# A change to a kernel

A Trainium2 kernel in Tile for eight cores. Each change is traced through the code before it is run; then its result is given, and at the end why.

## The reference

~~~python
import jax, jax.numpy as jnp
from jax import lax
import numpy as np
D_MODEL = 1024
BATCH = 1
SEQ = 1024
DEPTH = 1
D_RNN = D_MODEL
RG_HEADS = 4
RG_BLOCK = D_RNN // RG_HEADS
RG_C = 8.0
CONV4_WIDTH = 4
D_CONV = D_MODEL
CONV3_WIDTH = 3
D_FF = ((8 * D_MODEL + 3 * 256 - 1) // (3 * 256)) * 256
PLE_DIM = 256
EPS = 1e-6
IN_SPLITS = (D_RNN, D_RNN, D_CONV, D_CONV, D_CONV, D_MODEL, D_MODEL)
W_IN = sum(IN_SPLITS)
IN_OFFSETS = tuple(int(v) for v in np.cumsum(IN_SPLITS)[:-1])
kernel_name = "hybrid_rglru_shortconv_block"
def rmsnorm(x, g):
    xf = x.astype(jnp.float32)
    y = xf * lax.rsqrt(jnp.mean(xf * xf, axis=-1, keepdims=True) + EPS)
    return (y * g.astype(jnp.float32)).astype(x.dtype)
def causal_depthwise_conv(x, w):
    k_w = w.shape[0]
    t = x.shape[1]
    xp = jnp.pad(x, ((0, 0), (k_w - 1, 0), (0, 0)))
    y = xp[:, 0:t] * w[0]
    for k in range(1, k_w):
        y = y + xp[:, k:k + t] * w[k]
    return y
def block_diag_linear(x, w, b):
    bsz, t, _ = x.shape
    xh = x.reshape(bsz, t, RG_HEADS, RG_BLOCK)
    y = jnp.einsum("bthi,hij->bthj", xh, w) + b
    return y.reshape(bsz, t, RG_HEADS * RG_BLOCK)
def rg_lru(x, w_r, b_r, w_i, b_i, lam):
    r = jax.nn.sigmoid(block_diag_linear(x, w_r, b_r).astype(jnp.float32))
    i = jax.nn.sigmoid(block_diag_linear(x, w_i, b_i).astype(jnp.float32))
    log_a = -RG_C * r * jax.nn.softplus(-lam.astype(jnp.float32))
    a = jnp.exp(log_a)
    mult = jnp.sqrt(-jnp.expm1(2.0 * log_a))
    u = mult * (i * x.astype(jnp.float32))
    def step(h, au):
        a_t, u_t = au
        h = a_t * h + u_t
        return h, h
    h0 = jnp.zeros((x.shape[0], x.shape[2]), jnp.float32)
    _, hs = lax.scan(step, h0, (jnp.swapaxes(a, 0, 1), jnp.swapaxes(u, 0, 1)))
    return jnp.swapaxes(hs, 0, 1).astype(x.dtype)
def hybrid_layer(x, p_i, g_mix, w_in, conv4_w, conv4_b, w_rg_r, b_rg_r, w_rg_i, b_rg_i,
                 lru_lambda, conv3_w, w_out, g_ffn, w_gate_up, w_down, g_ple, w_ple_gate, w_ple):
    h = rmsnorm(x, g_mix)
    z = h @ w_in
    rnn_x, rnn_y, conv_b, conv_c, conv_x, gate_rnn, gate_conv = jnp.split(z, IN_OFFSETS, axis=-1)
    rnn_x = causal_depthwise_conv(rnn_x, conv4_w) + conv4_b
    y_rnn = jax.nn.gelu(rnn_y) * rg_lru(rnn_x, w_rg_r, b_rg_r, w_rg_i, b_rg_i, lru_lambda)
    y_conv = conv_b * causal_depthwise_conv(conv_c * conv_x, conv3_w)
    merged = jax.nn.sigmoid(gate_rnn) * y_rnn + jax.nn.sigmoid(gate_conv) * y_conv
    x = x + merged @ w_out
    h = rmsnorm(x, g_ffn)
    g, u = jnp.split(h @ w_gate_up, 2, axis=-1)
    x = x + (jax.nn.silu(g) * u) @ w_down
    gate = jax.nn.sigmoid(rmsnorm(x, g_ple) @ w_ple_gate)
    x = x + gate * (p_i @ w_ple)
    return x
def setup_float32(seed: int = 0) -> dict:
    key = jax.random.key(0)
    ks = jax.random.split(key, 20)
    def nrm(k, shape, fan_in):
        return jax.random.normal(k, shape, jnp.float32) * (fan_in ** -0.5)
    def gain(k, shape):
        return 1.0 + 0.05 * jax.random.normal(k, shape, jnp.float32)
    def bias(k, shape):
        return 0.02 * jax.random.normal(k, shape, jnp.float32)
    x = jax.random.normal(ks[0], (BATCH, SEQ, D_MODEL), jnp.float32)
    p = jax.random.normal(ks[1], (DEPTH, BATCH, SEQ, PLE_DIM), jnp.float32)
    g_mix = gain(ks[2], (DEPTH, D_MODEL))
    w_in = nrm(ks[3], (DEPTH, D_MODEL, W_IN), D_MODEL)
    conv4_w = nrm(ks[4], (DEPTH, CONV4_WIDTH, D_RNN), CONV4_WIDTH)
    conv4_b = bias(ks[5], (DEPTH, D_RNN))
    w_rg_r = nrm(ks[6], (DEPTH, RG_HEADS, RG_BLOCK, RG_BLOCK), RG_BLOCK)
    b_rg_r = bias(ks[7], (DEPTH, RG_HEADS, RG_BLOCK))
    w_rg_i = nrm(ks[8], (DEPTH, RG_HEADS, RG_BLOCK, RG_BLOCK), RG_BLOCK)
    b_rg_i = bias(ks[9], (DEPTH, RG_HEADS, RG_BLOCK))
    a_c = jax.random.uniform(ks[10], (DEPTH, D_RNN), jnp.float32, minval=0.9, maxval=0.999)
    a0 = a_c ** (1.0 / RG_C)
    lru_lambda = jnp.log(a0) - jnp.log1p(-a0)
    conv3_w = nrm(ks[11], (DEPTH, CONV3_WIDTH, D_CONV), CONV3_WIDTH)
    w_out = nrm(ks[12], (DEPTH, D_MODEL, D_MODEL), D_MODEL)
    g_ffn = gain(ks[13], (DEPTH, D_MODEL))
    w_gate_up = nrm(ks[14], (DEPTH, D_MODEL, 2 * D_FF), D_MODEL)
    w_down = nrm(ks[15], (DEPTH, D_FF, D_MODEL), D_FF)
    g_ple = gain(ks[16], (DEPTH, D_MODEL))
    w_ple_gate = nrm(ks[17], (DEPTH, D_MODEL, D_MODEL), D_MODEL)
    w_ple = nrm(ks[18], (DEPTH, PLE_DIM, D_MODEL), PLE_DIM)
    g_final = gain(ks[19], (D_MODEL,))
    return {"x": x, "p": p, "g_mix": g_mix, "w_in": w_in, "conv4_w": conv4_w,
            "conv4_b": conv4_b, "w_rg_r": w_rg_r, "b_rg_r": b_rg_r, "w_rg_i": w_rg_i,
            "b_rg_i": b_rg_i, "lru_lambda": lru_lambda, "conv3_w": conv3_w, "w_out": w_out,
            "g_ffn": g_ffn, "w_gate_up": w_gate_up, "w_down": w_down, "g_ple": g_ple,
            "w_ple_gate": w_ple_gate, "w_ple": w_ple, "g_final": g_final}
def reference_float32(x, p, g_mix, w_in, conv4_w, conv4_b, w_rg_r, b_rg_r, w_rg_i, b_rg_i,
              lru_lambda, conv3_w, w_out, g_ffn, w_gate_up, w_down, g_ple, w_ple_gate,
              w_ple, g_final):
    for i in range(DEPTH):
        x = hybrid_layer(x, p[i], g_mix[i], w_in[i], conv4_w[i], conv4_b[i], w_rg_r[i],
                         b_rg_r[i], w_rg_i[i], b_rg_i[i], lru_lambda[i], conv3_w[i], w_out[i],
                         g_ffn[i], w_gate_up[i], w_down[i], g_ple[i], w_ple_gate[i], w_ple[i])
    return rmsnorm(x, g_final)
_drawn_inputs = setup_float32
def setup_float32(seed=0):
    import zlib
    import numpy as np
    out = dict(_drawn_inputs(seed))
    spreads = {}
    factors = {'b_rg_r': 62.554, 'b_rg_i': 38.711, 'g_ple': 7.587}
    for name, (base, spread) in spreads.items():
        noise = np.random.default_rng([zlib.crc32(name.encode()), seed]).standard_normal(out[name].shape)
        drawn = base * np.exp(spread * noise) if base else spread * noise
        out[name] = __import__('jax').numpy.asarray(drawn.astype(out[name].dtype))
    for name, factor in factors.items():
        out[name] = (out[name] * factor).astype(out[name].dtype)
    return out
def setup_inputs():
    return {k: jnp.asarray(v).astype(jnp.bfloat16) for k, v in setup_float32(0).items()}
def reference(**inputs):
    out = reference_float32(**{k: v.astype(jnp.float32) for k, v in inputs.items()})
    return jax.tree.map(lambda v: v.astype(jnp.bfloat16), out)
~~~

## The kernel

This version passes the check below. Lines that stand in the diff are not repeated here, as marked.

~~~python
from contextlib import ExitStack
from concourse import mybir, bass
from concourse.masks import make_identity
from concourse.libnrt import PhysicalAddress, get_dma_mask_from_physical, logical_to_physical_core_id
from concourse.replica_groups import get_hbm_peer
BF = mybir.dt.bfloat16
F32 = mybir.dt.float32
ALU = mybir.AluOpType
ACT = mybir.ActivationFunctionType
ET = mybir.EngineType
EPS = 1e-6
GROUPS = [list(range(8))]
HALF = 512
TOK = 64
FFH = 1408
CHUNKS = ((0, 512), (512, 512), (1024, 384))
def input_shard_spec():
    own = ("core_a", "core_b", "hbm")
    return {
        "w_rg_r": (None, None, None, "hbm"),
        "w_rg_i": (None, None, None, "hbm"),
# ... lines 22 to 27 stand in the diff
    }
def kernel(tc, ins, outs):
# ... lines 30 to 35 stand in the diff
        wpool = es.enter_context(tc.sbuf_pool(name="wts", bufs=1))
        spool = es.enter_context(tc.sbuf_pool(name="stream", bufs=2))
        psum = es.enter_context(tc.psum_pool(name="psum", bufs=1))
        es.enter_context(tc.manual_schedule(engines={ET.PE, ET.Activation, ET.SP, ET.DVE, ET.Pool}))
        def mm_tile(name):
            return psum.tile([128, 512], F32, name=name, tag="mm", bufs=4)
        def aux_tile(name):
            return psum.tile([128, 512], F32, name=name, tag="aux", bufs=2)
        def tp_f32(name):
            return psum.tile([128, 512], F32, name=name, tag="tp", bufs=2)
        def tp_tile(name, shape):
            return psum.tile(shape, BF, name=name, tag="tp", bufs=2)
        rowsA = cpool.tile([32, 128], BF, name="rowsA")
        dve.memset(rowsA[:], 0.0)
        rowsG = cpool.tile([8, 128], BF, name="rowsG")
        rowsC = cpool.tile([16, 128], BF, name="rowsC")
        dve.memset(rowsC[:], 0.0)
        expo = cpool.tile([128, 2], F32, name="expo")
        dve.memset(expo[:], -0.5)
        mone = cpool.tile([128, 1], F32, name="mone")
        dve.memset(mone[:], -1.0)
        ident = cpool.tile([128, 128], BF, name="ident")
        make_identity(nc, ident[:])
        pairs = {}
        for kf in (1, 4):
            pairs[kf] = cpool.tile([128, 128], F32, name=f"pair{kf}")
            dve.memset(pairs[kf][:], 0.0)
            for a in range(2):
# ... lines 64 to 71 stand in the diff
        def ld(out, in_, limit=896 * 1024, after=None):
            q = sp.dma_start(out=out, in_=in_)
            ahead = 0
            for other, size in reversed(queue):
                if ahead + size > limit:
                    tc.add_manual_dep(
                        q.ins, other.ins.name,
                        mybir.DependencyInfo(mybir.DependencyClass.Sync, mybir.DependencyReason.DATA),
                        reason="bound the loads in flight")
                    break
                ahead += size
            if after is not None:
                tc.add_manual_dep(
                    q.ins, after.ins.name,
                    mybir.DependencyInfo(mybir.DependencyClass.Sync, mybir.DependencyReason.DATA),
                    reason="let a broadcast go first")
            size = 2
            for n in out.shape:
                size *= n
            queue.append((q, size))
        x_ap = ins["x"][0]
        xt = p1.tile([128, 1024], BF, name="xt")
        for s in range(2):
            ld(xt[s * TOK:(s + 1) * TOK, :], x_ap[bass.ds(pid * TOK + s * HALF, TOK), :])
        act.dma_start(out=rowsG[:], in_=ins["g_mix"][0].rearrange("(k p) -> k p", p=128))
        act.dma_start(out=rowsA[8:9, :], in_=ins["lru_lambda"][:, :])
        pool.dma_start(out=rowsA[9:13, :], in_=ins["conv4_w"][0])
        pool.dma_start(out=rowsA[13:14, :], in_=ins["conv4_b"][:, :])
        pool.dma_start(out=rowsA[14:17, :], in_=ins["conv3_w"][0])
        pool.dma_start(out=rowsA[17:18, :], in_=ins["b_rg_r"][0])
        pool.dma_start(out=rowsA[18:19, :], in_=ins["b_rg_i"][0])
        win = {}
        w_in = ins["w_in"][0].rearrange("(k p) c -> p k c", p=128)
        def load_win(name, blk, idx, after=None):
            win[name] = p1.tile([128, 8, 128], BF, name="win_" + name)
            ld(win[name][:], w_in[:, :, bass.ds(idx * 128 + blk * 1024, 128)], after=after)
        xs = []
        def load_xs(s):
            t = cpool.tile([128, 512], BF, name=f"xs{s}")
            for c in range(2):
                ld(t[c * 64:(c + 1) * 64, :],
                   x_ap[bass.ds(pid * TOK + s * HALF, TOK), c * 512:(c + 1) * 512])
            xs.append(t)
        load_win("Xw", 0, pid)
        load_win("C", 3, pid)
        xbuf = p1.tile([128, 3 + 1024], BF, name="xbuf")
        vbuf = p1.tile([128, 2 + 1024], BF, name="vbuf")
        for t, n in ((xbuf, 3), (vbuf, 2)):
            dve.memset(t[:, 0:n], 0.0)
        hzero = cpool.tile([128, 1], F32, name="hzero")
        dve.memset(hzero[:], 0.0)
        hprev = [hzero[:]]
        def ft(name):
            return p1.tile([128, 512], F32, name=name, tag="f", bufs=5)
        def bt(name):
            return p1.tile([128, 512], BF, name=name, tag="b", bufs=7)
        colsA = cpool.tile([128, 32], F32, name="colsA")
        colsC = cpool.tile([128, 16], F32, name="colsC")
        def columns(rows, cols, n):
            t = tp_tile("tpr", [128, n])
            pe.transpose(t[:], rows[:], ident[0:n, 0:n])
            dve.tensor_copy(cols[:], t[:])
        lam = colsA[:, 8:9]
        w4 = [colsA[:, 9 + i:10 + i] for i in range(4)]
        b4 = colsA[:, 13:14]
        w3 = [colsA[:, 14 + i:15 + i] for i in range(3)]
        hb = cpool.tile([128, 2], F32, name="hb")
        gcol = {"g_ffn": colsC[:, 0:8].rearrange("p (c j) -> p j c", c=2),
                "g_ple": colsC[:, 8:16].rearrange("p (c j) -> p j c", c=2)}
        lt = cpool.tile([128, 8], F32, name="lt")
        l2 = cpool.tile([128, 4], F32, name="l2")
        cc = cpool.tile([128, 2], F32, name="cc")
        def decay():
            act.activation(lt[:, 1:2], lam, ACT.Abs)
            act.activation(lt[:, 2:3], lt[:, 1:2], ACT.Exp, scale=-1.0)
            pool.tensor_scalar(lt[:, 3:4], lt[:, 2:3], 1.0, None, op0=ALU.add)
            act.activation(lt[:, 4:5], lt[:, 3:4], ACT.Ln)
            pool.tensor_scalar(lt[:, 5:6], lt[:, 3:4], -1.0, 1e-30, op0=ALU.add, op1=ALU.max)
            pool.tensor_tensor(lt[:, 6:7], lt[:, 5:6], mone[:], op=ALU.pow)
            pool.tensor_tensor(l2[:, 0:1], lt[:, 4:5], lt[:, 6:7], op=ALU.mult)
            pool.tensor_scalar(l2[:, 1:2], lt[:, 3:4], 1.0, None, op0=ALU.is_equal)
            pool.tensor_tensor(l2[:, 0:1], l2[:, 0:1], l2[:, 1:2], op=ALU.add)
            pool.tensor_tensor(l2[:, 2:3], l2[:, 0:1], lt[:, 2:3], op=ALU.mult)
            pool.tensor_scalar(l2[:, 3:4], lam, -1.0, 0.0, op0=ALU.mult, op1=ALU.max)
            pool.tensor_tensor(lt[:, 7:8], l2[:, 2:3], l2[:, 3:4], op=ALU.add)
            pool.tensor_scalar(cc[:, 0:1], lt[:, 7:8], -4.0, None, op0=ALU.mult)
            pool.tensor_scalar(cc[:, 1:2], lt[:, 7:8], 4.0, None, op0=ALU.mult)
        xT = [[p1.tile([128, 8, 4, TOK], BF, name=f"xT{h}{hf}") for hf in range(2)] for h in range(2)]
        xh = [[p1.tile([128, 4, TOK], BF, name=f"xh{h}{hf}") for hf in range(2)] for h in range(2)]
        def block(h, name, hfs=(0, 1), ps=None):
            ps = mm_tile("ps" + name) if ps is None else ps
            for hf in hfs:
                for k in range(4):
                    pe.matmul(ps[:], win[name][:, hf * 4 + k, :], xT[h][hf][:, :, k, :],
                              start=(hf == 0 and k == 0), stop=(hf == 1 and k == 3))
            return ps
        def conv4(h):
            lo = h * 512
            b = xbuf
            a0 = ft("cva")
            dve.tensor_scalar(a0[:], b[:, lo:lo + 512], w4[0], b4, op0=ALU.mult, op1=ALU.add)
            for j in range(1, 4):
                a1 = ft("cvb") if j < 3 else p1.tile([128, 512], BF, name="xc", tag="xc", bufs=2)
                dve.scalar_tensor_tensor(a1[:], b[:, lo + j:lo + j + 512], w4[j], a0[:], op0=ALU.mult, op1=ALU.add)
                a0 = a1
            return a0
        def entered(buffers, stream, sems=1):
# ... lines 179 to 184 stand in the diff
            act.activation(scrap[:], hzero[:], func)
        def half(h, hook):
            lo = h * 512
            if h == 0:
                cx, co, rem, xco = first
            else:
                xco = p1.tile([128, 512], BF, name="xco", tag="xco", bufs=2)
                cx, co, (rem,) = entered([xco[:]], f"x{h}")
            if h == 0:
                ps, psC = block(h, "Xw", (0,)), block(h, "C", (0,))
                block(h, "Xw", (1,), ps)
            else:
                ps = block(h, "Xw")
# ... lines 198 to 208 stand in the diff
            cx.__exit__(None, None, None)
            hook("Xw")
            psC = block(h, "C") if h else block(h, "C", (1,), psC)
            cC = bt("cC")
            act.copy(cC[:], psC[:])
            hook("C")
            psX = block(h, "X3")
            dve.tensor_tensor(vbuf[:, 2 + lo:2 + lo + 512], cC[:], psX[:], op=ALU.mult)
            s0 = p1.tile([128, 512], F32, name="s0", tag="s0", bufs=1)
            pool.tensor_scalar(s0[:], vbuf[:, lo:lo + 512], w3[0], None, op0=ALU.mult)
            s1 = p1.tile([128, 512], F32, name="s1", tag="s1", bufs=1)
            pool.tensor_scalar(s1[:], vbuf[:, lo + 1:lo + 513], w3[1], None, op0=ALU.mult)
            s2 = p1.tile([128, 512], F32, name="s2", tag="s2", bufs=1)
            pool.tensor_scalar(s2[:], vbuf[:, lo + 2:lo + 514], w3[2], None, op0=ALU.mult)
            pool.tensor_tensor(s2[:], s2[:], s1[:], op=ALU.add)
# ... lines 224 to 230 stand in the diff
            hook("Y")
            preload(ACT.Exp)
            if h == 0:
                psB = block(h, "B")
            pg = []
            for gi in range(2):
                pr_ = aux_tile("rg")
                pe.matmul(pr_[:], wrg[:, gi, 0, :], xcw[:], start=True, stop=False)
                pg.append(pr_)
            for gi in range(2):
                pe.matmul(pg[gi][:], wrg[:, gi, 1, :], xco[:], start=False, stop=True)
            if h == 1:
                psB = block(h, "B")
            tr = ft("tr")
            act.activation(tr[:], pg[0][:], ACT.Tanh, bias=hb[:, 0:1], scale=0.5)
            a = p1.tile([128, 512], F32, name="a", tag="a", bufs=1)
            act.activation(a[:], tr[:], ACT.Exp, bias=cc[:, 0:1], scale=cc[:, 0:1])
            th = ft("th")
# ... lines 249 to 255 stand in the diff
            dve.scalar_tensor_tensor(m2[:], a2[:], 1.0, th[:], op0=ALU.add, op1=ALU.mult)
            mu = ft("mu")
            act.activation(mu[:], m2[:], ACT.Sqrt, scale=0.25)
            preload(ACT.Gelu_apprx_tanh)
            wi = ft("wi")
            dve.scalar_tensor_tensor(wi[:], ti[:], 1.0, xcw[:], op0=ALU.add, op1=ALU.mult)
            yc = bt("yc")
            dve.tensor_tensor(yc[:], s2[:], psB[:], op=ALU.mult)
            u = ft("u")
            dve.tensor_tensor(u[:], wi[:], mu[:], op=ALU.mult)
            hs = p1.tile([128, 512], F32, name="hs", tag="hs", bufs=1)
            dve.tensor_tensor_scan(hs[:], a[:], u[:], hprev[0], op0=ALU.mult, op1=ALU.add)
            if h == 0:
                hprev[0] = cpool.tile([128, 1], F32, name="hlast")[:]
                dve.tensor_copy(hprev[0], hs[:, 511:512])
            psR = block(h, "GR")
            tR = bt("tR")
            act.activation(tR[:], psR[:], ACT.Tanh, scale=0.5)
            hook("GR")
            psG = block(h, "GC")
            tG = bt("tG")
# ... lines 277 to 282 stand in the diff
            dve.scalar_tensor_tensor(e1[:], tR[:], 1.0, gh[:], op0=ALU.add, op1=ALU.mult)
            e2 = bt("e2")
            dve.scalar_tensor_tensor(e2[:], tG[:], 1.0, yc[:], op0=ALU.add, op1=ALU.mult)
            m = p1.tile([128, 512], BF, name="m", tag="m", bufs=2)
            dve.tensor_tensor(m[:], e1[:], e2[:], op=ALU.add)
            n = co.remote_dma_broadcast_einops(mT[:], m[:], remote_sem=rem,
                                               rearrange="R p (S t) -> S p R t", sizes=dict(S=8))
            co.wait_inc(rem, n, acquire=[mT[:]])
            cx.__exit__(None, None, None)
            mTs[h] = mT
        x1 = [spool.tile([128, 512], F32, name=f"x1_{s}", bufs=1) for s in range(2)]
# ... lines 294 to 315 stand in the diff
            for i, j in enumerate(js):
                pe.transpose(tp[:, i, :, :], src[:, j * 128:(j + 1) * 128], ident[:])
# ... lines 318 to 327 stand in the diff
                pe.matmul(ps[0:64, :ln], lhsT, ra, start=(i == 0), stop=(i == n - 1))
                pe.matmul(ps[64:128, :ln], lhsT, rb, start=(i == 0), stop=(i == n - 1))
        sums = {}
        def w_out_stage(s):
            ps = mm_tile("pso")
# ... lines 333 to 356 stand in the diff
            gu_mm(s, ci, 0)
# ... lines 358 to 387 stand in the diff
            act.activation(pps[s][:], ps[:], ACT.Copy, scale=0.5)
        def ple_q(s, sl):
            pool.tensor_tensor(x1[s][:, sl], x1[s][:, sl], pps[s][:, sl], op=ALU.add)
        psz = {}
        PIECES = (slice(0, 320), slice(320, 512))
        def ple_mm(s, f):
            psz[s, f] = mm_tile("psz")
            sl = PIECES[f]
            for k in range(8):
                for c in range(2):
                    pe.matmul(psz[s, f][c * 64:(c + 1) * 64, 0:sl.stop - sl.start], hTs[s][:, k % 4, k // 4, :],
                              wpg[:, k, c * 512 + sl.start:c * 512 + sl.stop], start=(k == 0), stop=(k == 7))
        fin = {0: [], 1: []}
        def ple_act(s, f):
            sl = PIECES[f]
            act.activation(tgs[s][:, sl], psz[s, f][:, 0:sl.stop - sl.start], ACT.Tanh, scale=r_[s])
        def ple_dve(s, f):
            sl = PIECES[f]
            tg = tgs[s][:, sl]
            dve.tensor_tensor(tg, tg, pps[s][:, sl], op=ALU.mult)
            dve.tensor_tensor(x1[s][:, sl], tg, x1[s][:, sl], op=ALU.add)
            sq = spool.tile([128, 512], BF, name="sqs", tag="sqs", bufs=1)
            st = late.tile([128, 1], F32, name=f"st{s}{f}")
# ... lines 411 to 417 stand in the diff
                    logical_to_physical_core_id(arm.logical - rank, node), node_id=node)
                co.remote_dma(ev[:, rank, :], obs[s][:], remote_sem=sems[rank // 4], pid=root.pnc,
                              routing_id=root.rid,
                              dma_engine_mask=get_dma_mask_from_physical(arm.pa.phys, root.phys))
                if rank:
                    for sem, n in ((sems[0], 4), (sems[1], 2)):
                        for i in range(n):
                            co.remote_sem_update(sem, pid=arm.pa.pnc, routing_id=arm.pa.rid, dma_engine_mask=0xFFFF)
# ... lines 426 to 432 stand in the diff
                    for g in range(2):
                        for c in range(2):
                            sp.dma_start(out=o_v[s, c][:, g * 4:(g + 1) * 4, :],
                                         in_=ev[c * 64:(c + 1) * 64, g * 4:(g + 1) * 4, :])
        warm = tp_tile("warm", [128, 128])
        preload(ACT.Exp)
        for i in range(52):
            pe.transpose(warm[:], ident[:], ident[:])
        xco0 = p1.tile([128, 512], BF, name="xco", tag="xco", bufs=2)
        cx0, co0, sems0 = entered([xco0[:]] + [xT[h][hf][:] for h in range(2) for hf in range(2)], "x0", sems=5)
        ms = p1.tile([128, 2], F32, name="ms")
        me = p1.tile([128, 1], F32, name="me0")
        rs = p1.tile([128, 1], F32, name="rs0")
        xn = p1.tile([128, 1024], BF, name="xn")
        act.activation(xn[:, 0:512], xt[:, 0:512], ACT.Square, scale=1.0 / 32, accum_out=ms[:, 0:1])
        dve.scalar_tensor_tensor(xn[:, 512:1024], xt[:, 512:1024], 1.0 / 1024, xt[:, 512:1024],
                                 op0=ALU.mult, op1=ALU.mult, accum_out=ms[:, 1:2])
        dve.scalar_tensor_tensor(me[:], ms[:, 0:1], EPS, ms[:, 1:2], op0=ALU.add, op1=ALU.add)
        pool.tensor_tensor(rs[:], me[:], expo[:, 0:1], op=ALU.pow)
        colsG = cpool.tile([128, 8], F32, name="colsG")
        colt = aux_tile("colt")[:].bitcast(BF)[:, 0:8]
        pe.transpose(colt, rowsG[:], ident[0:8, 0:8])
        dve.tensor_copy(colsG[:], colt)
        for i in range(6):
            pe.transpose(warm[:], ident[:], ident[:])
        tps = []
        for hf in range(2):
            cs = slice(hf * 512, (hf + 1) * 512)
            dve.tensor_scalar(xn[:, cs], xt[:, cs], rs[:], None, op0=ALU.mult)
            tps.append(psum.tile([128, 4, 2, TOK], BF, name="tpx", tag="mm", bufs=4))
            for kk in range(4):
                pe.transpose(tps[hf][:, kk, :, :], xn[:, cs.start + kk * 128:cs.start + (kk + 1) * 128], ident[:])
        share_n = {}
        def share_ev(h, hf):
            return dve.tensor_tensor(xh[h][hf][:], tps[hf][:, :, h, :],
                                     colsG[:, hf * 4:hf * 4 + 4].unsqueeze(2).to_broadcast([128, 4, TOK]), op=ALU.mult)
        def share_send(h, hf):
            share_n[h, hf] = co0.remote_dma_broadcast_einops(
                xT[h][hf][:].rearrange("p r k t -> p r (k t)"), xh[h][hf][:].rearrange("p k t -> p (k t)"),
                remote_sem=sems0[1 + h * 2 + hf], repeat="R p f -> S p R f")
        gate = share_ev(0, 0)
        share_send(0, 0)
        share_ev(0, 1)
        share_send(0, 1)
        columns(rowsA, colsA, 32)
        dve.tensor_scalar(hb[:], colsA[:, 17:19], 0.5, None, op0=ALU.mult)
        for i in range(66):
            pe.transpose(warm[:], ident[:], ident[:])
        load_win("X3", 4, pid, after=gate)
        load_win("Y", 1, pid)
        load_win("B", 2, pid)
        wrg = p1.tile([128, 2, 2, 128], BF, name="wrg")
        for gi, nm in enumerate(("w_rg_r", "w_rg_i")):
            flat = ins[nm][0].rearrange("h i j -> (h i) j")
            ld(wrg[:, gi, 0, :], flat[bass.ds(pid * 128, 128), :])
            ld(wrg[:, gi, 1, :], flat[bass.ds(oth * 128, 128), :])
        load_win("GR", 5, pid)
        load_win("GC", 6, pid)
        load_xs(0)
        load_xs(1)
        w_out_v = ins["w_out"][0].rearrange("(k p) c -> p k c", p=128)
        for q in range(8):
            ld(wout[:, q, :], w_out_v[:, q, :])
        pr = cpool.tile([128, 256], BF, name="pr")
        for s in range(2):
# ... lines 498 to 507 stand in the diff
        for hf in range(2):
            share_ev(1, hf)
            co0.wait_inc(sems0[1 + hf], share_n[0, hf], acquire=[xT[0][hf][:]])
        for hf in range(2):
            share_send(1, hf)
        decay()
# ... lines 514 to 598 stand in the diff
        sl = PIECES[0]
        pool.tensor_tensor(x1[1][:, sl], x1[1][:, sl], gfin[:, sl], op=ALU.mult)
        ple_mm(1, 1)
        ple_act(1, 1)
# ... lines 603 to 609 stand in the diff
        out_store(0)
        out_store(1)
~~~

## The check

Each version is built for the chip and then run in the instruction-level simulator with its race detector on. The run must end, and the outputs must be finite and agree with the reference within bounds. A version can fail by a data race, a semaphore race, a deadlock, NaN or inf, wrong values, a read of memory that it has not written, or a refusal by the build. The simulator fills memory that was never written with NaN and refuses most reads of bytes that still belong to an earlier tile. Tile gives a tile its slot at its first write; tiles of one tag take their slots in the order in which the code first writes them, while other ready work may be reordered; a deadlock over slots is found when the kernel is built.

## Change 1, to the kernel above

~~~diff
--- before.py
+++ after.py
@@ -22,6 +22,7 @@
         "b_rg_r": (None, ("core_a", "core_b"), "hbm"),
         "b_rg_i": (None, ("core_a", "core_b"), "hbm"),
         "lru_lambda": (None, own),
+        "w_down": (None, "hbm", None),
         "conv3_w": (None, None, own),
         "conv4_w": (None, None, own),
         "conv4_b": (None, own),
@@ -30,6 +31,7 @@
     nc = tc.nc
     pe, act, dve, pool, sp = nc.tensor, nc.scalar, nc.vector, nc.gpsimd, nc.sync
     pid = sp.partition_id()
+    par = pid % 2
     oth = (pid // 2) * 2 + (pid + 1) % 2
     with ExitStack() as es:
         cpool = es.enter_context(tc.sbuf_pool(name="const", bufs=1))
@@ -64,8 +66,16 @@
                 for b in range(2):
                     dve.tensor_scalar(pairs[kf][a * 64:(a + 1) * 64, b * 64:(b + 1) * 64],
                                       ident[a * 64:(a + 1) * 64, a * 64:(a + 1) * 64], kf / 1024, None, op0=ALU.mult)
+        sel = []
+        for a in range(2):
+            sel.append(cpool.tile([128, 128], F32, name=f"sel{a}"))
+            dve.memset(sel[a][:], 0.0)
+            dve.tensor_copy(sel[a][:, a * 64:(a + 1) * 64], pairs[1][:, 0:64])
         wout = wpool.tile([128, 8, 1024], BF, name="wout")
-        wgu = wpool.tile([128, 8, 5632], BF, name="wgu")
+        wgu = wpool.tile([128, 8, 2 * FFH], BF, name="wgu")
+        wd = wpool.tile([128, 11, 1024], BF, name="wd")
+        wpg = wpool.tile([128, 8, 1024], BF, name="wpg")
+        wpl = wpool.tile([128, 2, 1024], BF, name="wpl")
         ppool = es.enter_context(ExitStack())
         p1 = ppool.enter_context(tc.sbuf_pool(name="p1", bufs=1))
         queue = []
@@ -179,6 +189,18 @@
             c = tc.collective(replica_groups=GROUPS, shared_outs=buffers, sems=sems, stream=stream)
             co = c.__enter__()
             return c, co, co.sems
+        def pair_send(co, sem, *moves):
+            for arm in tc.SwitchCoreId([ET.Pool], n=128):
+                peer = get_hbm_peer(arm.pa)
+                for out, in_ in moves:
+                    co.remote_dma(out, in_, remote_sem=sem, pid=peer.peer_pid, routing_id=peer.peer_routing_id,
+                                  dma_engine_mask=peer.peer_dma_mask)
+            co.wait_inc(sem, 16 * len(moves), acquire=[out for out, _ in moves])
+        hx = [cpool.tile([128, 2, 512], BF, name=f"hx{s}") for s in range(2)]
+        sx = [cpool.tile([128, 2], F32, name=f"sx{s}") for s in range(2)]
+        def hidden_moves(s):
+            return [(t[s][:, 1, :] if t is hx else t[s][:, 1:2], t[s][:, 0, :] if t is hx else t[s][:, 0:1])
+                    for t in (hx, sx)]
         mTs = {}
         scrap = cpool.tile([128, 1], F32, name="scrap")
         def preload(func):
@@ -198,11 +220,7 @@
             act.copy(xbuf[:, 3 + lo:3 + lo + 512], ps[:])
             xcw = conv4(h)
             hook("Xw0")
-            for arm in tc.SwitchCoreId([ET.Pool], n=128):
-                peer = get_hbm_peer(arm.pa)
-                co.remote_dma(xco[:], xcw[:], remote_sem=rem, pid=peer.peer_pid, routing_id=peer.peer_routing_id,
-                              dma_engine_mask=peer.peer_dma_mask)
-            co.wait_inc(rem, 16, acquire=[xco[:]])
+            pair_send(co, rem, (xco[:], xcw[:]))
             if h == 0:
                 for hf in range(2):
                     co.wait_inc(sems0[3 + hf], share_n[1, hf], acquire=[xT[1][hf][:]])
@@ -224,7 +242,8 @@
             pool.tensor_tensor(s2[:], s2[:], s0[:], op=ALU.add)
             hook("X3")
             mT = spool.tile([128, 8, TOK], BF, name="mT")
-            cx, co, (rem,) = entered([mT[:]], f"a{h}")
+            cx, co, sems = entered([mT[:]] + [t for t, _ in hidden_moves(0)] * h, f"a{h}", sems=1 + h)
+            rem = sems[0]
             psY = block(h, "Y")
             G = bt("G")
             act.activation(G[:], psY[:], ACT.Gelu_apprx_tanh)
@@ -249,7 +268,7 @@
             act.activation(th[:], tr[:], ACT.Tanh, bias=cc[:, 1:2], scale=cc[:, 1:2])
             ti = bt("ti")
             act.activation(ti[:], pg[1][:], ACT.Tanh, bias=hb[:, 1:2], scale=0.5)
-            hook("rg")
+            hook("rg", co, sems)
             a2 = ft("a2")
             dve.tensor_tensor(a2[:], a[:], a[:], op=ALU.mult)
             m2 = ft("m2")
@@ -277,6 +296,7 @@
             act.activation(tG[:], psG[:], ACT.Tanh, scale=0.5)
             if h == 1:
                 preload(ACT.Silu)
+            hook("GC")
             gh = bt("gh")
             dve.tensor_tensor(gh[:], G[:], hs[:], op=ALU.mult)
             e1 = bt("e1")
@@ -294,22 +314,22 @@
         xb = [spool.tile([128, 512], BF, name=f"xb_{s}", bufs=1) for s in range(2)]
         r_ = {}
         hTs, aTs = {}, {}
-        def stats_a(src, name):
+        def stats_a(src, out):
             sq = spool.tile([128, 512], BF, name="sqs", tag="sqs", bufs=1)
-            ss = cpool.tile([128, 1], F32, name=name)
-            act.activation(sq[:], src[:], ACT.Square, accum_out=ss[:])
-            return ss
-        def stats_b(parts, name, psum_tile=None):
-            n = len(parts)
-            me = cpool.tile([128, n], F32, name=name + "m")
-            r = cpool.tile([128, n], F32, name=name)
-            for i, (ss, k) in enumerate(parts):
-                pm = (psum_tile or aux_tile)("pm")
-                for j, t in enumerate(ss):
-                    pe.matmul(pm[:, 0:1], pairs[k][:], t, start=(j == 0), stop=(j == len(ss) - 1))
-                dve.tensor_scalar(me[:, i:i + 1], pm[:, 0:1], k * EPS, None, op0=ALU.add)
-            pool.tensor_tensor(r[:], me[:], expo[:, 0:n], op=ALU.pow)
-            return [r[:, i:i + 1] for i in range(n)]
+            act.activation(sq[:], src[:], ACT.Square, accum_out=out)
+        def stats_b(terms, k, name):
+            me = cpool.tile([128, 1], F32, name=name + "m")
+            r = cpool.tile([128, 1], F32, name=name)
+            pm = tp_f32("pm")
+            for j, (mat, t) in enumerate(terms):
+                pe.matmul(pm[:, 0:1], mat[:], t, start=(j == 0), stop=(j == len(terms) - 1))
+            dve.tensor_scalar(me[:], pm[:, 0:1], k * EPS, None, op0=ALU.add)
+            pool.tensor_tensor(r[:], me[:], expo[:, 0:1], op=ALU.pow)
+            return r[:]
+        def rstd(terms, k, name):
+            return stats_b([(pairs[k], t) for t in terms], k, name)
+        def rstd_pair(s):
+            return stats_b([(sel[a], sx[s][:, a:a + 1]) for a in range(2)], 1, f"rx{s}")
         def transposed(out, src, gains, js):
             n = len(js)
             tp = tp_tile("tph", [128, n, 2, TOK])
@@ -318,10 +338,12 @@
             sl = slice(js[0], js[0] + n)
             dve.tensor_tensor(out[:, sl, :, :], tp[:],
                               gains[:, sl, :].unsqueeze(3).to_broadcast([128, n, 2, TOK]), op=ALU.mult)
-        def hidden_T(s, g, js=(0, 1, 2, 3)):
-            if js[0] == 0:
-                hTs[s] = spool.tile([128, 4, 2, TOK], BF, name="hT", tag="hT", bufs=2)
-            transposed(hTs[s][:], xb[s], gcol[g], js)
+        def hidden_T(s):
+            transposed(hx[s][:, 0, :].rearrange("p (j c t) -> p j c t", j=4, c=2), xb[s], gcol["g_ffn"],
+                       (0, 1, 2, 3))
+        def hidden_T2(s):
+            hTs[s] = spool.tile([128, 4, 2, TOK], BF, name="hT", tag="hT", bufs=2)
+            transposed(hTs[s][:], xb[s], gcol["g_ple"], (0, 1, 2, 3))
         def colmm(ps, k_pairs, ln=512):
             n = len(k_pairs)
             for i, (lhsT, ra, rb) in enumerate(k_pairs):
@@ -333,24 +355,23 @@
             colmm(ps, [(mTs[s][:, k, :], wout[:, k, 0:512], wout[:, k, 512:1024]) for k in range(8)])
             dve.scalar_tensor_tensor(xb[s][:], ps[:], 0.5, xs[s][:], op0=ALU.mult, op1=ALU.add)
             dve.scalar_tensor_tensor(x1[s][:], ps[:], 0.5, xs[s][:], op0=ALU.mult, op1=ALU.add)
-            sums[s] = stats_a(x1[s], f"ss{s}")
+            stats_a(x1[s], sx[s][:, 0:1])
         pss = {}
         def gu_mm(s, ci, up, lo=0, hi=8):
             off, ln = CHUNKS[ci]
-            hT = hTs[s]
-            base = 2 * FFH * up + off
+            base = FFH * up + off
             if lo == 0:
                 pss[s, ci, up] = mm_tile("gu")
-            ps = pss[s, ci, up]
             for k in range(lo, hi):
-                for c in range(2):
-                    w0 = base + c * FFH
-                    pe.matmul(ps[c * 64:(c + 1) * 64, :ln], hT[:, k % 4, k // 4, :], wgu[:, k, w0:w0 + ln],
-                              start=(k == 0), stop=(k == 7))
+                o = (k % 4 * 2 + k // 4) * TOK
+                for a in range(2):
+                    pe.matmul(pss[s, ci, up][a * 64:(a + 1) * 64, :ln], hx[s][:, a, o:o + TOK],
+                              wgu[:, k, base:base + ln], start=(k == 0), stop=(k == 7))
         def gu_act(s, ci):
             ln = CHUNKS[ci][1]
-            sl = sls[ci % 2]
+            sl = late.tile([128, 512], BF, name="sl", tag="sl", bufs=2)
             act.activation(sl[:, :ln], pss[s, ci, 0][:, :ln], ACT.Silu, scale=r_[s])
+            avs[s, ci] = late.tile([128, 512], BF, name="av", tag="av", bufs=3)
             dve.scalar_tensor_tensor(avs[s, ci][:, :ln], pss[s, ci, 1][:, :ln], r_[s], sl[:, :ln],
                                      op0=ALU.mult, op1=ALU.mult)
         def gu_chunk(s, ci):
@@ -358,30 +379,31 @@
             gu_mm(s, ci, 1)
             gu_act(s, ci)
         def act_T(s, ci):
-            av = avs[s, ci]
             off, ln = CHUNKS[ci]
             nb = ln // 128
-            tp = tp_tile("tpa", [128, 4, 2, TOK])
+            tp = tp_tile("tpa", [128, 4, 128])
             for j in range(nb):
-                pe.transpose(tp[:, j, :, :], av[:, j * 128:(j + 1) * 128], ident[:])
+                pe.transpose(tp[:, j, :], avs[s, ci][:, j * 128:(j + 1) * 128], ident[:])
             j0 = off // 128
-            dve.tensor_copy(aTs[s][:, j0:j0 + nb, :, :], tp[:, 0:nb, :, :])
+            dve.tensor_copy(aTs[s][:, j0:j0 + nb, :], tp[:, 0:nb, :])
         psd = {}
-        def down(s, lo, hi, f0=0, fn=512):
-            if lo == 0:
-                psd[s] = aux_tile("psd")
-            for kk in range(lo, hi):
+        def down(s, slot):
+            ps = psd[s, slot] = aux_tile("psd")
+            for j in range(11):
                 for c in range(2):
-                    pe.matmul(psd[s][c * 64:(c + 1) * 64, 0:fn], aTs[s][:, kk % 11, kk // 11, :],
-                              wd[:, kk, c * 512 + f0:c * 512 + f0 + fn], start=(kk == 0), stop=(kk == 21))
-            if hi == 22:
-                sl = slice(f0, f0 + fn)
-                dve.tensor_tensor(xb[s][:, sl], psd[s][:, 0:fn], x1[s][:, sl], op=ALU.add)
-                dve.tensor_tensor(x1[s][:, sl], psd[s][:, 0:fn], x1[s][:, sl], op=ALU.add)
-                sq = spool.tile([128, 512], BF, name="sqs", tag="sqs", bufs=1)
-                st = late.tile([128, 1], F32, name=f"sd{s}{f0}")
-                act.activation(sq[:, 0:fn], x1[s][:, sl], ACT.Square, accum_out=st[:])
-                sums.setdefault((s, "d"), []).append(st[:])
+                    pe.matmul(ps[c * 64:(c + 1) * 64, :], aTs[s][:, j, slot * TOK:(slot + 1) * TOK],
+                              wd[:, j, c * 512:(c + 1) * 512], start=(j == 0), stop=(j == 10 and slot == 1))
+        def down_send(s):
+            act.copy(ys[s][:], psd[s, 1][:])
+            pair_send(co, sems[5 + s], (yr[s][:], ys[s][:]))
+        def down_add(s):
+            for c in range(2):
+                pe.matmul(psd[s, 0][c * 64:(c + 1) * 64, :], ident[:, c * 64:(c + 1) * 64], yr[s][:],
+                          start=False, stop=True)
+            dve.tensor_tensor(xb[s][:], psd[s, 0][:], x1[s][:], op=ALU.add)
+            dve.tensor_tensor(x1[s][:], psd[s, 0][:], x1[s][:], op=ALU.add)
+            sums[s] = late.tile([128, 1], F32, name=f"sd{s}")
+            stats_a(x1[s], sums[s][:])
         def ple_p(s):
             ps = mm_tile("psp")
             colmm(ps, [(pT[:, k, s, :], wpl[:, k, 0:512], wpl[:, k, 512:1024]) for k in range(2)])
@@ -411,7 +433,7 @@
             act.activation(sq[:, sl], x1[s][:, sl], ACT.Square, accum_out=st[:])
             fin[s].append(st[:])
         def out_send(s, co, sems):
-            ev = wout[:, :, s * 512:(s + 1) * 512]
+            ev = every[:, :, s * 512:(s + 1) * 512]
             for arm in tc.SwitchCoreId([ET.Pool], n=512):
                 node, rank = arm.node_id_4, arm.logical % 8
                 root = PhysicalAddress.from_phys(
@@ -426,7 +448,7 @@
             for g, n in ((0, 64), (1, 32)):
                 co.wait_inc(sems[g], n, acquire=[ev[:, g * 4:(g + 1) * 4, :]])
         def out_store(s):
-            ev = wout[:, :, s * 512:(s + 1) * 512]
+            ev = every[:, :, s * 512:(s + 1) * 512]
             o_v = outs[0][0].rearrange("(s r t) (c f) -> s c t r f", s=2, r=8, c=2)
             for arm in tc.SwitchCoreId([ET.SP], n=512):
                 if arm.logical % 8 == 0:
@@ -498,10 +520,18 @@
             ld(pr[s * 64:(s + 1) * 64, :], ins["p"][0, 0][bass.ds(pid * TOK + s * HALF, TOK), :])
         wgu_v = ins["w_gate_up"][0].rearrange("(k p) c -> p k c", p=128)
         for off, ln in CHUNKS:
-            for base in (0, FFH, 2 * FFH, 3 * FFH):
+            for up in range(2):
                 for kh in range(4):
                     sl = slice(kh * 2, kh * 2 + 2)
-                    ld(wgu[:, sl, base + off:base + off + ln], wgu_v[:, sl, base + off:base + off + ln])
+                    ld(wgu[:, sl, up * FFH + off:up * FFH + off + ln],
+                       wgu_v[:, sl, bass.ds(par * FFH + (up * 2 * FFH + off), ln)])
+        wd_v = ins["w_down"][0].rearrange("(k p) c -> p k c", p=128)
+        for q in range(11):
+            ld(wd[:, q, :], wd_v[:, q, :])
+        ld(wpl[:], ins["w_ple"][0].rearrange("(k p) c -> p k c", p=128))
+        wpg_v = ins["w_ple_gate"][0].rearrange("(k p) c -> p k c", p=128)
+        for q in range(8):
+            ld(wpg[:, q, :], wpg_v[:, q, :])
         gfin = cpool.tile([128, 512], BF, name="gfin")
         for c in range(2):
             ld(gfin[c * 64:(c + 1) * 64, :], ins["g_final"][c * 512:(c + 1) * 512].partition_broadcast(64))
@@ -514,85 +544,81 @@
         pool.dma_start(out=rowsC[0:8, :], in_=ins["g_ffn"][0].rearrange("(k p) -> k p", p=128))
         pool.dma_start(out=rowsC[8:16, :], in_=ins["g_ple"][0].rearrange("(k p) -> k p", p=128))
         first = (cx0, co0, sems0[0], xco0)
-        def hook0(at):
+        def hook0(at, *_):
             pass
-        def hook1(at):
+        def hook1(at, co=None, sems=None):
             if at == "C":
                 columns(rowsC, colsC, 16)
             elif at == "Y":
                 w_out_stage(0)
             elif at == "rg":
-                hidden_T(0, "g_ffn")
-                (r_[0],) = stats_b([([sums[0][:]], 1)], "r0", tp_f32)
+                hidden_T(0)
+                pair_send(co, sems[1], *hidden_moves(0))
+            elif at == "GC":
+                r_[0] = rstd_pair(0)
         half(0, hook0)
         half(1, hook1)
         ppool.close()
         late = es.enter_context(tc.sbuf_pool(name="late", bufs=1, reuse_waits="tile"))
-        sls = [late.tile([128, 512], BF, name=f"sl{i}") for i in range(2)]
         avs = {}
-        for s in range(2):
-            for ci in range(3 - s):
-                avs[s, ci] = late.tile([128, CHUNKS[ci][1]], BF, name=f"av{s}{ci}")
-            aTs[s] = late.tile([128, 11, 2, TOK], BF, name=f"aT{s}")
-        avs[1, 2] = avs[0, 0]
-        wd = late.tile([128, 22, 1024], BF, name="wd")
-        wpg = late.tile([128, 8, 1024], BF, name="wpg")
-        wpl = late.tile([128, 2, 1024], BF, name="wpl")
+        aTs = [late.tile([128, 11, 128], BF, name=f"aT{s}") for s in range(2)]
+        ys = [late.tile([128, 512], BF, name=f"ys{s}") for s in range(2)]
+        yr = [late.tile([128, 512], BF, name=f"yr{s}") for s in range(2)]
+        every = late.tile([128, 8, 1024], BF, name="every")
         pT = late.tile([128, 2, 2, TOK], BF, name="pT")
         tgs = [late.tile([128, 512], F32, name="tg")] * 2
         pps = [late.tile([128, 512], F32, name=f"pp{s}") for s in range(2)]
         obs = [late.tile([128, 512], BF, name=f"ob{s}") for s in range(2)]
-        wd_v = ins["w_down"][0].rearrange("(k p) c -> p k c", p=128)
-        for q in range(22):
-            ld(wd[:, q, :], wd_v[:, q, :])
-        ld(wpl[:], ins["w_ple"][0].rearrange("(k p) c -> p k c", p=128))
-        wpg_v = ins["w_ple_gate"][0].rearrange("(k p) c -> p k c", p=128)
-        for q in range(8):
-            ld(wpg[:, q, :], wpg_v[:, q, :])
+        cx, co, sems = entered([every[:], hx[1][:, 1, :], sx[1][:, 1:2], yr[0][:], yr[1][:]], "o", sems=7)
         gu_chunk(0, 0)
-        gu_mm(0, 1, 0)
+        gu_chunk(0, 1)
         w_out_stage(1)
-        gu_mm(0, 1, 1, 0, 4)
-        hidden_T(1, "g_ffn")
-        gu_mm(0, 1, 1, 4, 8)
-        gu_act(0, 1)
         act_T(0, 0)
-        (r_[1],) = stats_b([([sums[1][:]], 1)], "r1")
-        cx, co, sems = entered([wout[:]], "o", sems=4)
-        gu_chunk(1, 0)
+        gu_mm(0, 2, 0)
+        gu_mm(0, 2, 1, 0, 4)
+        hidden_T(1)
+        pair_send(co, sems[4], *hidden_moves(1))
+        gu_mm(0, 2, 1, 4, 8)
+        gu_act(0, 2)
         act_T(0, 1)
-        gu_chunk(1, 1)
-        act_T(1, 0)
-        gu_chunk(0, 2)
-        act_T(1, 1)
-        gu_chunk(1, 2)
-        act_T(0, 2)
-        down(0, 0, 22)
-        act_T(1, 2)
         tpp = tp_tile("tpp", [128, 2, 2, TOK])
         for k in range(2):
             pe.transpose(tpp[:, k, :, :], pr[:, k * 128:(k + 1) * 128], ident[:])
         dve.tensor_copy(pT[:], tpp[:])
         ALL = slice(0, 512)
-        down(1, 0, 8)
-        hidden_T(0, "g_ple")
-        (r_[0],) = stats_b([(sums[0, "d"], 4)], "h0", tp_f32)
+        act_T(0, 2)
+        down(0, 1)
+        down_send(0)
+        down(0, 0)
+        r_[1] = rstd_pair(1)
+        gu_chunk(1, 0)
+        down_add(0)
+        gu_chunk(1, 1)
+        act_T(1, 0)
+        hidden_T2(0)
+        r_[0] = rstd([sums[0][:]], 4, "h0")
         ple_p(0)
+        ple_q(0, ALL)
+        gu_chunk(1, 2)
+        act_T(1, 1)
         ple_p(1)
-        ple_q(0, ALL)
-        down(1, 8, 22)
+        act_T(1, 2)
+        down(1, 1)
+        down_send(1)
+        down(1, 0)
         ple_mm(0, 0)
         ple_act(0, 0)
-        hidden_T(1, "g_ple")
-        (r_[1],) = stats_b([(sums[1, "d"], 4)], "h1", tp_f32)
-        ple_q(1, ALL)
         ple_dve(0, 0)
+        down_add(1)
         ple_mm(0, 1)
         ple_act(0, 1)
+        hidden_T2(1)
+        r_[1] = rstd([sums[1][:]], 4, "h1")
+        ple_q(1, ALL)
         ple_dve(0, 1)
         ple_mm(1, 0)
         ple_act(1, 0)
-        (rf0,) = stats_b([(fin[0], 1)], "rf0", tp_f32)
+        rf0 = rstd(fin[0], 1, "rf0")
         dve.scalar_tensor_tensor(obs[0][:], x1[0][:], rf0, gfin[:], op0=ALU.mult, op1=ALU.mult)
         out_send(0, co, sems[0:2])
         ple_dve(1, 0)
@@ -603,7 +629,7 @@
         ple_dve(1, 1)
         sl = PIECES[1]
         pool.tensor_tensor(x1[1][:, sl], x1[1][:, sl], gfin[:, sl], op=ALU.mult)
-        (rf1,) = stats_b([(fin[1], 1)], "rf1", tp_f32)
+        rf1 = rstd(fin[1], 1, "rf1")
         dve.tensor_scalar(obs[1][:], x1[1][:], rf1, None, op0=ALU.mult)
         out_send(1, co, sems[2:4])
         cx.__exit__(None, None, None)
~~~

### Trace

1. The diff in order.
 - `w_down` gets an `"hbm"` split and `par = pid % 2` appears.
 - `sel[0..1]` are new in the const pool. `wgu` shrinks to 2816 columns, and `wd`, `wpg`, `wpl` move to `wpool`.
 - `pair_send`, `hx`, `sx` and `hidden_moves` are new. The `a1` collective gets two semaphores.
 - `hook("rg", co, sems)` now sends, and `hook("GC")` is new.
 - `stats_b` takes (matrix, column) terms on tag `tp`. `gu_mm`, `gu_act`, `act_T` and `down` run over two token slots, with new `down_send` and `down_add`.
 - Output gathering moves from `wout` to `every`. Loads move earlier, and the tail is reordered under collective `o` with 7 semaphores.

2. Does the weight split agree with the activations? D_FF is (8959//768)*256 = 2816, so FFH = 1408 = 11*128. The gate load reads columns `par*1408 + up*2816 + off`. Its last trip has par 1, up 1, off 1024, ln 384, ending at 1408+2816+1024+384 = 5632, exactly the width. It lands at `up*1408+off`, which `gu_mm` reads as `base`. The local `w_down` has 1408 rows, so k = 11 and `wd[:, q]` is filled for q 0..10. `w_rg_r` splits its last dimension by `"hbm"` and `oth` flips the low bit of pid, so the hbm half is pid%2 = par. The halves match.

3. Do `hx` indices match? `hidden_T` writes `hx[s][:,0,:]` at j*128+c*64+t. `gu_mm` uses `o = (k % 4 * 2 + k // 4) * TOK`: k=0 gives 0, k=5 gives (1*2+1)*64 = 192 (j=1, c=1), k=7 gives 448, ending at 512. Feature block k is c*4+j, agreeing with `gcol` and with `wgu[:, k]`. Slot a goes to PSUM partitions a*64, so rows 0-63 are own tokens and 64-127 the peer's.

4. Does the scale follow that order? `pairs[1][:,0:64]` holds 1/1024 where p%64 equals the column. `sel[a]` places it at columns a*64 with zeros elsewhere. `sel[0]` with `sx[:,0]` plus `sel[1]` with `sx[:,1]` gives own means in rows 0-63 and peer means in 64-127. Both matmuls write all 128 rows, the first with start, so the sum is complete. The old k=4 factor survives in `rstd(..., 4, ...)`, giving half the rstd for the tanh gate.

5. Are the bytes in `sx` and `hx` written before being sent? `sx[0][:,0:1]` comes from `stats_a` in `w_out_stage(0)` at hook `Y`. `hidden_T(0)` runs at `rg` before `pair_send`. For s=1, `w_out_stage(1)` and `hidden_T(1)` both precede the send. The receiving slots are in `shared_outs` of `a1` (`* h`, so only when h=1) and of `o`. They are acquired by `wait_inc`, and `rstd_pair` and `gu_mm` follow it.

6. Semaphore counts. One peer DMA added 16 in the old code. `pair_send` with two moves waits 32 on a semaphore used only there (`sems[1]` of `a1`, `sems[4]` of `o`); one move waits 16 on `sems[5]`, `sems[6]` or the old `rem`. `out_send` keeps 0:2 and 2:4, so no index is shared. Its 64 and 32 are unchanged; non-root cores add 4*16 and 2*16 to match. An intermediate value cannot satisfy a wait, since all increments of one semaphore are counted.

7. Can the new Pool waits block each other? Pool sends before it waits on both cores. At `rg` the send needs PE, DVE and ACT work already queued ahead. Pool then runs: `o` entry, send and wait on 4, send and wait on 5, the pow of `rx1`, the pow of `h0`, `ple_q(0)`, send and wait on 6. The send on 5 needs `down(0, 1)`, which needs `r_[0]`, whose pow was issued at `GC` before `o`. The send on 6 needs `gu_act(1, 2)` and `r_[1]`, whose pow is behind wait 5 only. No cycle follows.

8. PSUM slots. Tag `mm` (4): g000, g001, g010, g011, pso, g020, g021, g100, g101, g110, g111, psp0, g120, g121, psp1, psz. `pso` takes the bank `gu_act(0, 0)` frees; psp0 takes that of g100, freed by `gu_act(1, 0)`, queued earlier. Tag `aux` (2): psd01, psd00, psd11, psd10. psd11 needs the `down_send(0)` copy and psd10 needs the `down_add(0)` reads; both come earlier. Apart from `warm`, which nothing reads, tag `tp` tiles are each drained by DVE in code order.

9. Does the open group in `psd[s,0]` survive? `down(s, 0)` starts at j=0 and never stops, then `down_add` adds with start False, stop True. The Trainium skill's PSUM page says that `first_mm` clears only the bank and quadrants written. The c=0 and c=1 tiles occupy different quadrants, and work in between uses other banks. `ident[:, c*64:(c+1)*64]` picks rows c*64+m of `yr`, so peer partials land on own tokens. Slot 1 stops at j=10 before ACT copies all 128 rows into `ys`.

10. Tagged SBUF: `av` has 3 buffers. The fourth write, av(1,0), needs `act_T(0, 0)`, already issued; av(1,1) and av(1,2) need `act_T(0, 1)` and `act_T(0, 2)`, likewise earlier. `act_T` reads nb = 4, 4, 3 blocks, within the written ln. `aTs` receives j 0..10.

11. Space per partition in the p1 phase: `wpool` 16384+45056+22528+16384+4096 = 104448. The const pool is about 11.7 KB, stream 11264, p1 about 75.9 KB. The sum is near 203400 against about 208 KiB, about 9 KiB to spare. `late` is far smaller than p1.

12. `every` and `yr` lie over closed p1 memory. They are named in `entered` before any peer may write, as `mT` and `xco` are when fresh, and `reuse_waits="tile"` covers the earlier owners. Only rank 0 reads `every`, after `wait_inc` with acquire.

13. Could the 4-byte `sx` column race its neighbour? ACT writes column 0 while the peer's DMA writes column 1. The bytes are disjoint. The DMA page notes read-modify-write below 512 B; whether that is a hazard here on silicon, and whether the simulator models it, is not shown.

14. Values: `ys` rounds a half-sum to bf16 before the add, a relative error of about 2^-9, comparable to the bf16 output. `down_add` writes `xb` and the sum of squares before `ple_q`, which keeps the PLE norm ahead of the update to `x1`.

15. No certain fault was met. The riskiest access is the peer write into `hx[1][:,1,:]` and `sx[1][:,1:2]` under `o`; it closes by `entered([every[:], hx[1][:, 1, :], sx[1][:, 1:2], ...` and the `wait_inc` of 32. The forecast is a pass, with residual doubt over sub-tile shared outputs.

Verdict before the run: it passes the check (chance of passing: 77 in 100).

### Result

The version passed the check.

## Why change 1 passed

A near version produced NaN or inf:

~~~text
concourse.bass_interp.WorkerFailure: Worker process crashed during simulation: 2 (exit code 1), 3 (exit code 1), 7 (exit code 1)
Worker 2 raised bass_rust.NonfiniteError: hx0_184 has 1 nan elements, 0.0015199416342412452%
(The other workers' errors are in this exception's `raised`, and on stderr.)
~~~

From that version to this one (the hunks that bear on the fault; 5 others are left out):

~~~diff
--- before.py
+++ after.py
@@ -190,11 +190,16 @@
             co = c.__enter__()
             return c, co, co.sems
-        def pair_send(co, out, in_, sem):
+        def pair_send(co, sem, *moves):
             for arm in tc.SwitchCoreId([ET.Pool], n=128):
                 peer = get_hbm_peer(arm.pa)
-                co.remote_dma(out, in_, remote_sem=sem, pid=peer.peer_pid, routing_id=peer.peer_routing_id,
-                              dma_engine_mask=peer.peer_dma_mask)
-            co.wait_inc(sem, 16, acquire=[out])
-        hx = [cpool.tile([128, 2, 514], BF, name=f"hx{s}") for s in range(2)]
+                for out, in_ in moves:
+                    co.remote_dma(out, in_, remote_sem=sem, pid=peer.peer_pid, routing_id=peer.peer_routing_id,
+                                  dma_engine_mask=peer.peer_dma_mask)
+            co.wait_inc(sem, 16 * len(moves), acquire=[out for out, _ in moves])
+        hx = [cpool.tile([128, 2, 512], BF, name=f"hx{s}") for s in range(2)]
+        sx = [cpool.tile([128, 2], F32, name=f"sx{s}") for s in range(2)]
+        def hidden_moves(s):
+            return [(t[s][:, 1, :] if t is hx else t[s][:, 1:2], t[s][:, 0, :] if t is hx else t[s][:, 0:1])
+                    for t in (hx, sx)]
         mTs = {}
         scrap = cpool.tile([128, 1], F32, name="scrap")
@@ -325,5 +330,5 @@
             return stats_b([(pairs[k], t) for t in terms], k, name)
         def rstd_pair(s):
-            return stats_b([(sel[a], hx[s][:, a, 512:514].bitcast(F32)) for a in range(2)], 1, f"rx{s}")
+            return stats_b([(sel[a], sx[s][:, a:a + 1]) for a in range(2)], 1, f"rx{s}")
         def transposed(out, src, gains, js):
             n = len(js)
@@ -351,5 +356,5 @@
             dve.scalar_tensor_tensor(xb[s][:], ps[:], 0.5, xs[s][:], op0=ALU.mult, op1=ALU.add)
             dve.scalar_tensor_tensor(x1[s][:], ps[:], 0.5, xs[s][:], op0=ALU.mult, op1=ALU.add)
-            stats_a(x1[s], hx[s][:, 0, 512:514].bitcast(F32))
+            stats_a(x1[s], sx[s][:, 0:1])
         pss = {}
         def gu_mm(s, ci, up, lo=0, hi=8):
@@ -549,5 +554,5 @@
             elif at == "rg":
                 hidden_T(0)
-                pair_send(co, hx[0][:, 1, :], hx[0][:, 0, :], sems[1])
+                pair_send(co, sems[1], *hidden_moves(0))
             elif at == "GC":
                 r_[0] = rstd_pair(0)
@@ -573,5 +578,5 @@
         gu_mm(0, 2, 1, 0, 4)
         hidden_T(1)
-        pair_send(co, hx[1][:, 1, :], hx[1][:, 0, :], sems[4])
+        pair_send(co, sems[4], *hidden_moves(1))
         gu_mm(0, 2, 1, 4, 8)
         gu_act(0, 2)
~~~

The fragile place is the transport of the fp32 sum of squares beside the bf16 hidden state. `sx` is its own `F32` tile. `stats_a(x1[s], sx[s][:, 0:1])` writes it, `hidden_moves` sends `sx[s][:, 0:1]` to `sx[s][:, 1:2]` as fp32, and `rstd_pair` reads both columns as fp32. Both moves share one semaphore, whose declared count is 16 * 2 = 32, with both destinations in `acquire`. No byte is therefore ever judged as a bf16 number it is not.

In the near version `hx` was `[128, 2, 514]` in BF. The sum was stored through `.bitcast(F32)` in columns 512:514, and `hx[0][:, 0, :]` was sent as bf16. The low half of a valid fp32 can have all its bf16 exponent bits set. The message gives 1 NaN at 0.00152 %. 1/65792 is that share, and 128 * 514 = 65792, one slot of `hx0`. The read blamed is thus likely an operand of that send. The message does not name the instruction.

The message's share is counted in bf16 elements of `hx0`, which fits one rule: the simulator checks an operand for finiteness in the dtype of the view through which it is read, here bf16, since `hx[0][:, 0, :]` takes no bitcast. The Trainium skill, on the DMA engines, gives the default DMA operation as memcpy, so a same-dtype copy should carry those bits unharmed on a chip (not run).

The trace in hindsight. The forecast was right. Steps 5 and 6 decided it: `sx` is written before the send, and two moves meet a count of 32. No step asked why the sum has its own `F32` tile, which is what the near version lacked.

Step 7 is false: "send and wait on 4, send and wait on 5" and "whose pow is behind wait 5 only". `co.wait_inc` without `block_collective=True` holds no engine; later accesses to the acquired buffers wait.



The result settles the doubt over sub-tile shared outputs and, in the simulator only, step 13's 4-byte column.

To carry over. When a change packs an fp32 value beside bf16 data to send both, check which dtype each transfer declares: bits of a finite fp32 can read as a bf16 NaN to a simulator that checks operands.
